# A change to a kernel

A Trainium2 kernel in Tile. Each change is traced through the code before it is run; then its result is given, and at the end why.

## The inputs

From the reference program:

~~~python
D_MODEL = 1024
BATCH = 1
SEQ = 256
DEPTH = 1
D_MIX = 1024
FOX_HEADS = 6
FOX_HEAD_DIM = 64
FOX_WIDTH = FOX_HEADS * FOX_HEAD_DIM
Q_BLOCK = 128
GLA_HEADS = 4
GLA_DV = 96
GLA_DK = 48
GLA_KWIDTH = GLA_HEADS * GLA_DK
GLA_VWIDTH = GLA_HEADS * GLA_DV
GLA_GATE_RANK = 16
GLA_GATE_TAU = 16.0
GLA_CHUNK = 64
POOL_WINDOWS = (2, 4, 8, 16)
POOL_GROUP = 64
POOL_WIDTH = len(POOL_WINDOWS) * POOL_GROUP
IN_SPLITS = (FOX_WIDTH, FOX_WIDTH, FOX_WIDTH, FOX_HEADS,
             GLA_KWIDTH, GLA_KWIDTH, GLA_VWIDTH, GLA_VWIDTH, GLA_GATE_RANK,
             POOL_WIDTH)
IN_OFFSETS = tuple(int(o) for o in np.cumsum(IN_SPLITS)[:-1])
N_IN = sum(IN_SPLITS)
FORGET_OFFSET = 3 * FOX_WIDTH
N_EXPERTS = 32
TOP_K = 4
D_EXPERT = 1024
SWIGLU_ALPHA = 1.702
SWIGLU_LIMIT = 7.0
MOE_BLOCK = 256
N_MOD = 6
LN_EPS = 1e-5
RMS_EPS = 1e-6
DEEPNORM_ALPHA = (2 * DEPTH) ** 0.25
DEEPNORM_BETA = (8 * DEPTH) ** -0.25
kernel_name = 'hybrid_fox_gla_pool_moe_deepnorm'
~~~

The reference program's inputs, by name, type and shape:

~~~text
x: float32 [1, 256, 1024]
c: float32 [1, 1024]
w_ada: float32 [1, 1024, 6144]
b_ada: float32 [1, 6144]
w_in: float32 [1, 1024, 2582]
b_in: float32 [1, 2582]
gla_w_a2: float32 [1, 16, 192]
gla_b_a: float32 [1, 192]
gla_norm_g: float32 [1, 384]
pool_w: float32 [1, 4, 64, 64]
pool_scale: float32 [1, 256]
w_out: float32 [1, 1024, 1024]
ln1_g: float32 [1, 1024]
ln1_b: float32 [1, 1024]
w_router: float32 [1, 1024, 32]
b_router: float32 [1, 32]
w_gate_up: float32 [1, 32, 1024, 2048]
b_gate_up: float32 [1, 32, 2048]
w_down: float32 [1, 32, 1024, 1024]
b_down: float32 [1, 32, 1024]
ln2_g: float32 [1, 1024]
ln2_b: float32 [1, 1024]
~~~

## The kernel

This version passes the check below.

~~~python
from contextlib import ExitStack
import numpy as np
import concourse.bass as bass
import concourse.tile as tile
from concourse import mybir
from concourse._compat import with_exitstack
F32 = mybir.dt.float32
BF16 = mybir.dt.bfloat16
I32 = mybir.dt.int32
U32 = mybir.dt.uint32
AF = mybir.ActivationFunctionType
OP = mybir.AluOpType
AX = mybir.AxisListType
PSUM = bass.MemoryType.PSUM
P = 128
D = 1024
KT = D // P
S = 256
TT = S // P
NE = 32
TOPK = 4
DE = 1024
CAP = 64
NA, NB = 5, 3
PAIR_MORE = 6
FH, FD = 6, 64
GH, GK, GV = 4, 48, 96
GKW, GVW = GH * GK, GH * GV
RANK = 16
TAU = 16.0
CH = 64
WINS = (2, 4, 8, 16)
PG = 64
ALPHA = 2.0 ** 0.25
LIMIT = 7.0
SW_ALPHA = 1.702
LN_EPS = 1e-5
RMS_EPS = 1e-6
NEG = -1e30
C_FQ, C_FK, C_FV, C_FF = 0, 384, 768, 1152
C_GQ, C_GK, C_GV, C_GR, C_GA, C_PU = 1158, 1350, 1542, 1926, 2310, 2326
N_IN = 2582
O_FV, O_FF, O_GQ, O_GK, O_GA, O_PU, O_GV, O_GR, ZN = 0, 384, 390, 582, 774, 790, 1046, 1430, 1814
W1, W2, Z1 = 1520, 1926, 1024
K_ID, K_E4, K_TRIC, K_AFTC, K_TRII, K_TRIS, K_MASK, K_IOTA = 0, 128, 256, 384, 512, 768, 896, 1152
K_E32, K_I4, K_BAND = 1216, 1248, 1280
K_END = K_BAND + 4 * 384
R_G1, R_G2, R_L1G, R_L1B, R_L2G, R_L2B, R_END = 0, 2, 4, 6, 8, 10, 12
def shape_constants():
    k = np.zeros((P, K_END), np.float32)
    i = np.arange(P)
    a, b = i[:, None], i[None, :]
    same = (a // CH) == (b // CH)
    k[:, K_ID:K_ID + P] = a == b
    k[:, K_TRIC:K_TRIC + P] = same & (a <= b)
    k[:, K_AFTC:K_AFTC + P] = same & (a > b)
    k[:, K_TRII:K_TRII + P] = a <= b
    k[:, K_TRII + P:K_TRII + 2 * P] = 1.0
    k[:, K_TRIS:K_TRIS + P] = a < b
    k[:, K_MASK + P:K_MASK + 2 * P] = np.where(b <= a, 0.0, NEG)
    k[:, K_IOTA:K_IOTA + CAP] = 1.0 + np.arange(CAP)
    k[:, K_E32:K_E32 + NE] = np.arange(NE)
    k[:, K_E4:K_E4 + P] = i[:, None] % 32 == 0
    k[:, K_I4:K_I4 + NE] = i[:, None] % 32 == np.arange(NE)
    s = np.arange(S)
    for w, win in enumerate(WINS):
        band = ((s[None, :] - a >= 0) & (s[None, :] - a < win)) / np.minimum(s + 1, win)[None, :]
        band = band - (s[None, :] == a)
        late = ((b - a >= 0) & (b - a < win)) / float(win) - (a == b)
        k[:, K_BAND + w * 384:K_BAND + w * 384 + S] = band
        k[:, K_BAND + w * 384 + S:K_BAND + (w + 1) * 384] = late
    return k
def by_twos(v):
    return v.reshape(D // 256, P, 2).transpose(0, 2, 1).reshape(-1)
def packed_columns(c, b_ada, b_in, pool_scale, ln1_g, ln1_b, b_router):
    b = b_ada[0]
    v = [b[:3 * D], by_twos(b[3 * D:4 * D]), by_twos(b[4 * D:5 * D]), b[5 * D:], b_in[0, :C_FV], pool_scale[0], c[0],
         by_twos(ln1_g[0]), by_twos(ln1_b[0]), np.pad(b_router[0], (0, P - NE))]
    return np.ascontiguousarray(np.concatenate(v).reshape(-1, P).T)
def packed_biases(b_in, gla_b_a, gla_norm_g):
    b = b_in[0]
    return np.concatenate([b[C_FV:C_GV], b[C_GA:], b[C_GV:C_GA], gla_b_a[0], gla_norm_g[0]])
def packed_rows(b_ada, ln1_g, ln1_b, ln2_g, ln2_b):
    v = [b_ada[0, 2 * D:3 * D], b_ada[0, 5 * D:], ln1_g[0], ln1_b[0], ln2_g[0], ln2_b[0]]
    return np.concatenate([np.concatenate(v).reshape(R_END, 512), np.zeros((32 - R_END, 512), np.float32)])
@with_exitstack
def block_kernel(ctx: ExitStack, tc, x, w_ada, w_in, gla_w_a2, pool_w, w_out, w_router, w_gate_up, b_gate_up,
                 w_down, b_down, cols, biases, rows, consts, out):
    nc = tc.nc
    V, A, G, T, SY = nc.vector, nc.scalar, nc.gpsimd, nc.tensor, nc.sync
    const = ctx.enter_context(tc.tile_pool(name="const", bufs=1))
    rings = [ctx.enter_context(tc.tile_pool(name="ring", bufs=NA))]
    turn = [0]
    def ring_tile(name):
        i = 0
        if len(rings) > 1:
            i = int(turn[0] % (NA + NB) >= NA)
            turn[0] += 1
        return rings[i].tile([P, 4096], F32, tag="w", name=name)
    def twos(a, k):
        return a[..., k // 2 * 256 + k % 2:k // 2 * 256 + 256:2]
    def mm(o, l, r, start, stop, **kw):
        T.matmul(o, l, r, start=start, stop=stop, skip_group_check=True, **kw)
    colv = const.tile([P, 81], F32, name="colv")
    A.dma_start(colv, cols)
    kc = const.tile([P, K_BAND], F32, name="kc")
    A.dma_start(kc[:, 0:2 * P], consts[:, 0:2 * P])
    ident = kc[:, K_ID:K_ID + P]
    trii = kc[:, K_TRII:K_TRII + 2 * P]
    ones = kc[:, K_TRII + P:K_TRII + 2 * P]
    iota1 = kc[:, K_IOTA:K_IOTA + CAP]
    n1 = const.tile([P, TT, D], F32, name="n1")
    xs = n1
    hA = const.tile([P, KT], F32, name="hA")
    hB = const.tile([P, KT], F32, name="hB")
    posm = const.tile([P, TT, NE], F32, name="posm")
    gat = const.tile([P, TT, NE], F32, name="gat")
    gT = const.tile([NE, S], F32, name="gT")
    cond = const.tile([P, KT], F32, name="cond")
    cnti = const.tile([P, NE + 1], I32, name="cnti")
    g2p = const.tile([P, D], F32, name="g2p")
    row3 = const.tile([96, 512], BF16, name="row3")
    bg3 = const.tile([96, 4, 512], BF16, name="bg3")
    sel = const.tile([96, NE], BF16, name="sel")
    def add_row(o, r, n, start):
        mm(o, sel[:, r:r + 1].to_broadcast([96, P]), row3[:, :n], start, True)
    half = const.tile([P, 8], F32, name="half")
    V.memset(half, -0.5)
    def rsqrt(o, var, scale, eps, n, pool, name):
        t = pool.tile([P, 8], F32, tag="rsq", name=name)
        V.tensor_scalar(t[:, :n], var, scale, eps, op0=OP.mult, op1=OP.add)
        G.tensor_tensor(o, t[:, :n], half[:, :n], op=OP.pow)
    def layer_norm_stats(st, pool, name):
        mv = pool.tile([P, 2], F32, tag=f"mv{name}", name=f"mv{name}")
        V.bn_aggr(mv, st.rearrange("p a b -> p (a b)"))
        rs = pool.tile([P, 1], F32, tag=f"rs{name}", name=f"rs{name}")
        rsqrt(rs, mv[:, 1:2], 1.0, LN_EPS, 1, pool, f"rt{name}")
        return mv[:, 0:1], rs
    with tc.tile_pool(name="early", bufs=1) as ea, tc.tile_pool(name="late", bufs=1, side="right") as la_, \
            tc.tile_pool(name="pps", bufs=4, space=PSUM) as pps:
        def bank(name, tag="b"):
            return pps.tile([P, 512], F32, tag=tag, name=name)
        ada, wz1 = [], []
        def load_ada1(cc):
            t = ring_tile(f"ada1_{cc}")
            if cc == 0:
                t = t.rearrange("p (a k s n) -> p a k s n", a=2, k=KT, s=2)
                ada.append(t.rearrange("p a k s n -> p a k (s n)"))
                return [lambda a=a: [SY.dma_start(t[:, a, :, h], w_ada[0, :, h * D + a * P:h * D + (a + 1) * P]
                                                  .rearrange("(k p) n -> p k n", p=P)) for h in range(2)]
                        for a in range(2)]
            t = t.rearrange("p (k s n) -> p k s n", k=KT, s=2)
            for h in range(2):
                SY.dma_start(t[:, :, h], w_ada[0, :, h * D + cc * 256:h * D + (cc + 1) * 256]
                             .rearrange("(k p) n -> p k n", p=P))
            ada.append(t.rearrange("p k s n -> p k (s n)"))
        def load_z1(k):
            if k % 2 == 0:
                wz1.append(ring_tile(f"wz1_{k // 2}")[:, 0:2 * (C_FV + Z1)].rearrange("p (k n) -> p k n", k=2))
            t = wz1[-1][:, k % 2]
            SY.dma_start(t[:, 0:W1], w_in[0, k * P:(k + 1) * P, 0:W1])
            SY.dma_start(t[:, W1:], w_in[0, k * P:(k + 1) * P, C_GA:])
        def load_cols(j, nm):
            ts = []
            for i in range(2):
                t = ring_tile(f"{nm}_{i}").rearrange("p (k n) -> p k n", n=D)
                SY.dma_start(t, w_ada[0, i * 512:(i + 1) * 512, j * D:(j + 1) * D].rearrange("(k p) n -> p k n", p=P))
                ts.append(t)
            return ts
        first_ada = load_ada1(0)
        xv = x[0].rearrange("(t p) d -> p t d", p=P)
        first_ada[0]()
        SY.dma_start(xs[:, :, 0:256], xv[:, :, 0:256])
        load_z1(0)
        SY.dma_start(xs[:, :, 256:], xv[:, :, 256:])
        first_ada[1]()
        load_ada1(1)
        load_z1(1)
        SY.dma_start(kc[:, 2 * P:], consts[:, 2 * P:K_BAND])
        rowf = la_.tile([96, 512], F32, tag="kin", name="rowf")
        for j in range(3):
            SY.dma_start(rowf[32 * j:32 * j + 32], rows)
        load_z1(2)
        load_ada1(2)
        load_z1(3)
        load_z1(4)
        load_ada1(3)
        for k in range(5, KT):
            load_z1(k)
        bgf = []
        for h in range(2):
            bgf.append(la_.tile([96, 2, 512], F32, tag=("acc", "g1p")[h], name=f"bgf{h}"))
            for j in range(3):
                SY.dma_start(bgf[h][32 * j:32 * j + 32], b_gate_up[0, 16 * h:16 * h + 16]
                             .rearrange("(g e) (c n) -> (e c) g n", g=2, c=4))
        zb = ea.tile([P, ZN + GKW + GVW], F32, name="zb")
        SY.dma_start(zb, biases.partition_broadcast(P))
        wa2 = ea.tile([RANK, GKW], F32, name="wa2")
        SY.dma_start(wa2, gla_w_a2[0])
        bandt = ea.tile([P, 4, 384], F32, tag="s1", name="bandt")
        SY.dma_start(bandt, consts[:, K_BAND:].rearrange("p (w n) -> p w n", w=4))
        pw = ea.tile([P, 2, PG], F32, name="pw")
        SY.dma_start(pw, pool_w[0].rearrange("(a b) c d -> (b c) a d", b=2))
        wr = la_.tile([P, KT, NE], F32, name="wr")
        wz2 = []
        def load_z2(i):
            c0, c1 = ((W1, W2), (W2, C_GA))[i]
            wz2.append(ring_tile(f"wz2_{i}")[:, 0:KT * (c1 - c0)].rearrange("p (k n) -> p k n", k=KT))
            SY.dma_start(wz2[i], w_in[0, :, c0:c1].rearrange("(k p) n -> p k n", p=P))
        load_z2(0)
        ada_m = [load_cols(3, "adam0")]
        load_z2(1)
        ada_m.append(load_cols(4, "adam1"))
        wo = {}
        for i, ks in enumerate(((0, 1, 2, 6), (7, 3, 4, 5))):
            t = ring_tile(f"wo{i}").rearrange("p (k n) -> p k n", n=D)
            for j, k in enumerate(ks):
                wo[k] = t[:, j]
            j, k = (0, 0) if i == 0 else (1, 3)
            SY.dma_start(t[:, j:j + 3], w_out[0, k * P:(k + 3) * P, :].rearrange("(k p) n -> p k n", p=P))
            j, k = (3, 6) if i == 0 else (0, 7)
            SY.dma_start(t[:, j], w_out[0, k * P:(k + 1) * P, :])
        SY.dma_start(wr.rearrange("p (i k) n -> p i k n", k=2), w_router[0].rearrange("(i p k) n -> p i k n", p=P, k=2))
        ada_g1 = load_cols(2, "adag1")
        ada_g2 = load_cols(5, "adag2")
        G.tensor_copy(sel, kc[0:96, K_I4:K_I4 + NE])
        def three_terms(o, a):
            G.tensor_copy(o, a)
            for j in range(2):
                for r in range(j + 1, 3):
                    r = slice(32 * r, 32 * r + 32)
                    G.tensor_sub(a[r], a[r], o[r])
                    G.tensor_copy(o[r], a[r])
        three_terms(row3, rowf)
        for h in range(2):
            three_terms(bg3[:, 2 * h:2 * h + 2], bgf[h])
        V.tensor_scalar(colv[:, 8:16], colv[:, 8:16], 1.0, None, op0=OP.add)
        V.tensor_scalar(colv[:, 32:40], colv[:, 32:40], 1.0, None, op0=OP.add)
        A.activation(cond, colv[:, 56:64], AF.Sigmoid)
        V.tensor_mul(cond, cond, colv[:, 56:64])
        hT = la_.tile([P, KT, S], F32, tag="hT", name="hT")
        m1 = la_.tile([P, 2, KT], F32, name="m1")
        def grouped(b, w, n):
            for k in range(KT):
                g = slice(32 * (k // 2), 32 * (k // 2) + 32)
                mm(b[g, 0:n], cond[:, k:k + 1].to_broadcast([P, 32]), w(k), k % 2 == 0, k % 2 == 1)
        e4 = kc[:, K_E4:K_E4 + P]
        def modulate(k0, n):
            nm = f"{k0}"
            w = ada[k0 // 2]
            part = la_.tile([P, 512], F32, tag="part", name=f"part{nm}")
            if k0 < 4:
                b = bank(f"pp{nm}")
                grouped(b, lambda k: w[:, k0, k] if n == 1 else w[:, k], 2 * n * P)
                A.copy(part[:, 0:2 * n * P], b[:, 0:2 * n * P])
            else:
                V.tensor_scalar(part, w[:, 0], cond[:, 0:1], None, op0=OP.mult)
                for k in range(1, KT):
                    V.scalar_tensor_tensor(part, w[:, k], cond[:, k:k + 1], part, op0=OP.mult, op1=OP.add)
            b = bank(f"pm{nm}")[:, 0:8 * n].rearrange("p (s k m) -> p s k m", s=2, k=n)
            for q in range(2 * n):
                mm(b[:, q // n, q % n], part[:, q * P:(q + 1) * P], (e4 if k0 < 4 else ones)[:, 0:4], True, True)
            V.tensor_add(m1[:, :, k0:k0 + n], b[:, :, :, 0],
                         colv[:, 0:16].rearrange("p (s k) -> p s k", s=2)[:, :, k0:k0 + n])
            for k in range(k0, k0 + n):
                if k % 2:
                    A.activation(hT[:, k], hT[:, k], AF.Identity, bias=m1[:, 0, k:k + 1], scale=m1[:, 1, k:k + 1])
                else:
                    V.tensor_scalar(hT[:, k], hT[:, k], m1[:, 1, k:k + 1], m1[:, 0, k:k + 1], op0=OP.mult, op1=OP.add)
        def tokens_to_columns(q, tag):
            b = bank(f"xT{q}", tag).rearrange("p (k s) -> p k s", k=2)
            for kk in range(2):
                for t in range(TT):
                    T.transpose(b[:, kk, t * P:(t + 1) * P], xs[:, t, (2 * q + kk) * P:(2 * q + kk + 1) * P], ident)
            if q % 2:
                A.copy(hT[:, 2 * q:2 * q + 2], b)
            else:
                V.tensor_copy(hT[:, 2 * q:2 * q + 2], b)
        tokens_to_columns(0, "z")
        modulate(0, 1)
        pqk = [bank(f"pqk{i}").rearrange("p (a s) -> p a s", a=2) for i in range(3)]
        pzt = [[bank(f"pz{t}{n}", "z") for n in range(2)] for t in range(TT)]
        for k in range(KT):
            w = wz1[k // 2][:, k % 2]
            for m in range(6):
                mm(pqk[m // 2][:, m % 2], w[:, m * P:(m + 1) * P], hT[:, k], k == 0 and m % 2 == 0, k == KT - 1)
            if k == 0:
                modulate(1, 1)
                tokens_to_columns(1, "b")
            elif k == 1:
                modulate(2, 2)
                tokens_to_columns(2, "b")
            elif k in (2, 4):
                modulate(k + 2, 2)
                if k == 2:
                    tokens_to_columns(3, "b")
            for t in range(TT):
                for n in range(2):
                    mm(pzt[t][n], hT[:, k, t * P:(t + 1) * P], w[:, C_FV + n * 512:C_FV + (n + 1) * 512],
                       k == 0, k == KT - 1)
        z1 = ea.tile([P, TT, O_GV], F32, name="z1")
        z2 = la_.tile([P, TT, ZN - O_GV], F32, name="z2")
        a = W1 - C_FV
        for t in range(TT):
            V.tensor_add(z1[:, t, 512:a], pzt[t][1][:, 0:a - 512], zb[:, 512:a])
            V.tensor_add(z1[:, t, O_GA:O_GV], pzt[t][1][:, a - 512:], zb[:, O_GA:O_GV])
            V.tensor_add(z1[:, t, 0:512], pzt[t][0], zb[:, 0:512])
        u_ff = z1[:, :, O_FF:O_FF + FH]
        u_gq = z1[:, :, O_GQ:O_GQ + GKW]
        u_gk = z1[:, :, O_GK:O_GK + GKW]
        u_ga = z1[:, :, O_GA:O_GA + RANK]
        z_fv = z1[:, :, O_FV:O_FF]
        z_gv = z2[:, :, 0:GVW]
        z_gr = z2[:, :, GVW:]
        qz = ea.tile([P, FH, S], F32, tag="qz", name="qz")
        kz = ea.tile([P, FH, S], F32, tag="kz", name="kz")
        G.memset(qz, 0.0)
        G.memset(kz, 0.0)
        for m in range(6):
            for h2 in range(2):
                r = slice(64 * h2, 64 * h2 + 64)
                bias = colv[r, 48 + m:49 + m]
                src = pqk[m // 2][r, m % 2]
                if m < 3:
                    V.tensor_scalar(qz[r, 2 * m + h2], src, bias, FD ** -0.5, op0=OP.add, op1=OP.mult)
                else:
                    A.activation(kz[r, 2 * (m - 3) + h2], src, AF.Identity, bias=bias)
        def second_part(n):
            c0, c1 = ((W1, W2), (W2, C_GA))[n]
            for t in range(TT):
                b = bank(f"pz2{t}{n}", "z")
                for k in range(KT):
                    mm(b[:, :c1 - c0], hT[:, k, t * P:(t + 1) * P], wz2[n][:, k], k == 0, k == KT - 1)
                if n == 0:
                    o = C_GV - W1
                    V.tensor_add(z1[:, t, O_GA - o:O_GA], b[:, :o], zb[:, O_GA - o:O_GA])
                    V.tensor_add(z2[:, t, 0:GVW], b[:, o:c1 - c0], zb[:, O_GV:O_GR])
                else:
                    V.tensor_add(z2[:, t, GVW:], b[:, :c1 - c0], zb[:, O_GR:ZN])
        lin = ea.tile([P, TT, FH + GKW], F32, name="lin")
        gaT = ea.tile([RANK, S], F32, name="gaT")
        b = bank("gaT")
        for t in range(TT):
            T.transpose(b[:RANK, t * P:(t + 1) * P], u_ga[:, t], ident)
        V.tensor_copy(gaT, b[:RANK, :S])
        b = bank("pla").rearrange("p (t n) -> p t n", t=TT)
        for t in range(TT):
            mm(b[:, t, :GKW], gaT[:, t * P:(t + 1) * P], wa2, True, True)
        V.tensor_add(lin[:, :, FH:], b[:, :, :GKW], zb[:, None, ZN:ZN + GKW].to_broadcast([P, TT, GKW]))
        V.tensor_copy(lin[:, :, 0:FH], u_ff)
        lab = ea.tile([P, TT, FH + GKW], F32, name="lab")
        neg = ea.tile([P, TT, FH + GKW], F32, tag="tmp", name="neg")
        V.tensor_scalar(neg, lin, 0.0, None, op0=OP.min)
        V.scalar_tensor_tensor(lab, neg, 2.0, lin, op0=OP.mult, op1=OP.subtract)
        A.activation(lab, lab, AF.Exp)
        A.activation(lab, lab, AF.Ln, bias=1.0)
        V.tensor_sub(lab, neg, lab)
        ls = lab[:, :, 0:FH]
        la = lin[:, :, FH:]
        V.tensor_scalar(la, lab[:, :, FH:], 1.0 / TAU, None, op0=OP.mult)
        second_part(0)
        lsp = ea.tile([P, TT, FH // 2, 65], F32, tag="s0", name="lsp")
        G.memset(lsp, 0.0)
        for h2 in range(2):
            V.tensor_scalar(lsp[:, :, :, 64 * (1 - h2)], ls[:, :, h2:FH:2], -1.0, None, op0=OP.mult)
        V.memset(qz[64:65, 0:FH:2], 1.0)
        V.memset(qz[0:1, 1:FH:2], 1.0)
        for ms in ((0, 1), (2,)):
            b = bank(f"pF{ms[0]}")[:, 0:len(ms) * S].rearrange("p (m s) -> p m s", s=S)
            for j, m in enumerate(ms):
                mm(b[:65, j], lsp[:, 0, m], trii, j == 0, False)
                mm(b[:65, j, P:], lsp[:, 1, m], trii[:, :P], False, True)
            h = 2 * ms[0]
            V.tensor_copy(kz[64:65, h:h + 2 * len(ms):2], b[64:65])
            A.copy(kz[0:1, h + 1:h + 2 * len(ms):2], b[0:1])
        b = bank("pFq")
        mm(b[:, 0:FH], trii[:, :P], ls[:, 0], True, True)
        mm(b[:, FH:2 * FH], ones, ls[:, 0], True, False)
        mm(b[:, FH:2 * FH], trii[:, :P], ls[:, 1], False, True)
        Fq = ea.tile([P, 2 * FH], F32, name="Fq")
        V.tensor_copy(Fq, b[:, :2 * FH])
        oT = la_.tile([P, KT, S], F32, name="oT")
        pm = ea.tile([P, 2, S], F32, tag="pm", name="pm")
        for a in range(2):
            b = bank(f"pp{a}")
            for j in range(2):
                w = 2 * a + j
                r = slice(64 * j, 64 * j + 64)
                u = z1[:, :, O_PU + w * PG:O_PU + (w + 1) * PG]
                mm(b[r, :S], u[:, 0], bandt[:, w, 0:S], True, False)
                mm(b[r, P:S], u[:, 1], bandt[:, w, S:384], False, True)
            A.copy(pm[:, a], b[:, :S])
        for a in range(2):
            b = bank(f"pq{a}")
            for j in range(2):
                r = slice(64 * j, 64 * j + 64)
                mm(b[r, :S], pw[r, a], pm[r, a], True, True)
            V.tensor_scalar(oT[:, 6 + a], b[:, :S], colv[:, 54 + a:55 + a], None, op0=OP.mult)
        ss = [ea.tile([P, FH, P], F32, tag="s0", name="sc0"), ea.tile([P, FH, S], F32, tag="s1", name="sc1")]
        for t in range(TT):
            n = (t + 1) * P
            s = ss[t]
            for h in range(FH):
                b = bank(f"ps{t}_{h}")
                mm(b[:, :n], qz[:, h, t * P:(t + 1) * P], kz[:, h, :n], True, True)
                V.scalar_tensor_tensor(s[:, h], b[:, :n], Fq[:, t * FH + h:t * FH + h + 1],
                                       kc[:, K_MASK + S - n:K_MASK + S], op0=OP.add, op1=OP.add)
            mx = ea.tile([P, FH], F32, tag="mx", name=f"mx{t}")
            V.tensor_reduce(mx, s, axis=AX.X, op=OP.max, negate=True)
            sm = ea.tile([P, FH], F32, tag="sm", name=f"sm{t}")
            for h in range(FH):
                A.activation(s[:, h], s[:, h], AF.Exp, bias=mx[:, h:h + 1], accum_out=sm[:, h:h + 1])
            V.reciprocal(sm, sm)
            V.tensor_mul(s, s, sm[:, :, None].to_broadcast([P, FH, n]))
        def padded(name):
            t = la_.tile([P, TT, GH, 64], F32, tag=name, name=name)
            G.memset(t, 0.0)
            return t
        eb, qin, kin, kout = padded("eb"), padded("qin"), padded("kin"), padded("kout")
        tmp = ea.tile([P, TT, GKW], F32, tag="tmp", name="tmp")
        def heads(a):
            return a.rearrange("p t (h d) -> p t h d", h=GH)
        pb = bank("pb").rearrange("p (t n) -> p t n", t=TT)
        pa = bank("pa").rearrange("p (t n) -> p t n", t=TT)
        for t in range(TT):
            mm(pb[:, t, :GKW], kc[:, K_TRIC:K_TRIC + P], la[:, t], True, True)
        for t in range(TT):
            mm(pa[:, t, :GKW], kc[:, K_AFTC:K_AFTC + P], la[:, t], True, True)
        for t in range(TT):
            A.activation(eb[:, t, :, :GK], pb[:, t, :GKW].rearrange("p (h d) -> p h d", h=GH), AF.Exp)
        A.activation(tmp, pb[:, :, :GKW], AF.Exp, scale=-1.0)
        V.tensor_mul(kin[:, :, :, :GK], heads(u_gk), heads(tmp))
        tmp2 = ea.tile([P, TT, GKW], F32, tag="pm", name="tmp2")
        A.activation(tmp2, pa[:, :, :GKW], AF.Exp)
        V.tensor_mul(kout[:, :, :, :GK], heads(u_gk), heads(tmp2))
        for t in range(TT):
            V.scalar_tensor_tensor(qin[:, t, :, :GK], u_gq[:, t].rearrange("p (h d) -> p h d", h=GH), GK ** -0.5,
                                   eb[:, t, :, :GK], op0=OP.mult, op1=OP.mult)
        def tr_pairs(src, name, kind="ends"):
            d = la_.tile([P, {"split": GH}.get(kind, 2), S if kind != "ends" else S // CH], F32, name=name)
            b = bank(f"p{name}").rearrange("p (a s) -> p a s", a=2)
            for a in range(2):
                for t in range(TT):
                    T.transpose(b[:, a, t * P:(t + 1) * P], src[:, t, 2 * a:2 * a + 2, :].rearrange("p h d -> p (h d)"), ident)
            if kind == "split":
                G.memset(d, 0.0)
                V.tensor_copy(d[0:64, 0:GH:2], b[0:64])
                A.copy(d[64:P, 1:GH:2], b[64:P])
            else:
                V.tensor_copy(d, b if kind == "all" else b[:, :, CH - 1::CH])
            return d
        ebT, qT, kT = tr_pairs(eb, "ebT"), tr_pairs(qin, "qT", "split"), tr_pairs(kin, "kT", "all")
        second_part(1)
        m2 = la_.tile([P, 2, KT], F32, name="m2")
        for j in range(2):
            acc = la_.tile([P, D], F32, tag=("acc", "g1p")[j], name=f"accm{j}")
            A.mul(acc, ada_m[j][0][:, 0], cond[:, 0:1])
            for k in range(1, KT):
                V.scalar_tensor_tensor(acc, ada_m[j][k // 4][:, k % 4], cond[:, k:k + 1], acc, op0=OP.mult, op1=OP.add)
            b = bank(f"pcol{j}", "z")[:, 0:32].rearrange("p (q m) -> p q m", q=8)
            for q in range(8):
                mm(b[:, q], twos(acc, q), ones[:, 0:4], True, True)
            V.tensor_add(m2[:, j], b[:, :, 0], colv[:, 24 + 8 * j:32 + 8 * j])
        V.tensor_mul(hA, m2[:, 1], colv[:, 64:72])
        V.tensor_mul(hB, m2[:, 1], colv[:, 72:80])
        V.tensor_add(hB, hB, m2[:, 0])
        for m in range(3):
            po = bank(f"po{m}")
            for h2 in range(2):
                h = 2 * m + h2
                b = bank(f"ppT{h}")
                T.transpose(b[:, 0:P], ss[0][:, h], ident)
                for k in range(2):
                    T.transpose(b[:, (1 + k) * P:(2 + k) * P], ss[1][:, h, k * P:(k + 1) * P], ident)
                pT = ea.tile([P, 384], F32, tag=f"pT{h2}", name=f"pT{h}")
                A.copy(pT, b[:, :384])
                r = slice(64 * h2, 64 * h2 + 64)
                hd = slice(h * FD, (h + 1) * FD)
                mm(po[r, 0:S], z_fv[:, 0, hd], pT[:, 0:S], True, False)
                mm(po[r, P:S], z_fv[:, 1, hd], pT[:, S:384], False, True)
            V.tensor_copy(oT[:, m], po[:, :S])
        sg = ea.tile([P, TT, GVW], F32, tag="kz", name="sg")
        A.activation(sg, z_gr, AF.Sigmoid)
        V.tensor_mul(sg, sg, z_gr)
        V.tensor_mul(sg, sg, zb[:, None, ZN + GKW:].to_broadcast([P, TT, GVW]))
        st = {}
        sts = ea.tile([P, 2, 3, 192], F32, tag="qz", name="sts")
        for a in range(2):
            for n in range(3):
                t, r0 = n // 2, (n % 2) * CH
                b = bank(f"kv{a}{n}")
                mm(b[:, :192], kout[r0:r0 + CH, t, 2 * a:2 * a + 2, :].rearrange("p h d -> p (h d)"),
                   z_gv[r0:r0 + CH, t, a * 192:(a + 1) * 192], True, True)
                st[a, n + 1] = sts[:, a, n]
                if n == 0:
                    V.tensor_copy(st[a, 1], b[:, :192])
                else:
                    V.scalar_tensor_tensor(st[a, n + 1], st[a, n], ebT[:, a, n:n + 1], b[:, :192],
                                           op0=OP.mult, op1=OP.add)
        o_gla = la_.tile([P, TT, GVW], F32, name="o_gla")
        for t in range(TT):
            b = bank(f"at{t}").rearrange("p (h n) -> p h n", h=GH)
            at = la_.tile([P, GH, P], F32, tag=("eb", "kin")[t], name=f"at{t}")
            G.memset(at, 0.0)
            for h in range(GH):
                mm(b[:, h], kT[:, h // 2, t * P:(t + 1) * P], qT[:, h, t * P:(t + 1) * P], True, True)
            V.copy_predicated(at, kc[:, None, K_TRIC:K_TRIC + P].bitcast(U32).to_broadcast([P, GH, P]), b)
            po = bank(f"pg{t}")
            for h in range(GH):
                hv = slice(h * GV, (h + 1) * GV)
                mm(po[:, hv], at[:, h], z_gv[:, t, hv], True, False)
                for cc in range(2):
                    n = 2 * t + cc
                    if n:
                        mm(po[cc * CH:(cc + 1) * CH, hv], qT[:, h, n * CH:(n + 1) * CH],
                           st[h // 2, n][:, (h % 2) * GV:(h % 2 + 1) * GV], False, True)
            sq = la_.tile([P, 512], F32, tag="part", name=f"sq{t}")[:, 0:GVW]
            A.activation(sq, po[:, :GVW], AF.Square)
            ms = la_.tile([P, GH], F32, tag="ms", name=f"ms{t}")
            V.tensor_reduce(ms, sq.rearrange("p (h d) -> p h d", h=GH), axis=AX.X, op=OP.add)
            rs = la_.tile([P, GH], F32, tag="rsg", name=f"rsg{t}")
            rsqrt(rs, ms, 1.0 / GV, RMS_EPS, GH, la_, f"rtg{t}")
            og = o_gla[:, t].rearrange("p (h d) -> p h d", h=GH)
            V.tensor_mul(og, po[:, :GVW].rearrange("p (h d) -> p h d", h=GH), rs[:, :, None].to_broadcast([P, GH, GV]))
            V.tensor_mul(o_gla[:, t], o_gla[:, t], sg[:, t])
        g1p = la_.tile([P, D], F32, tag="g1p", name="g1p")
        for ts, acc in ((ada_g1, la_.tile([P, D], F32, tag="acc", name="acc1")), (ada_g2, g2p)):
            V.tensor_scalar(acc, ts[0][:, 0], cond[:, 0:1], None, op0=OP.mult)
            for k in range(1, KT):
                V.scalar_tensor_tensor(acc, ts[k // 4][:, k % 4], cond[:, k:k + 1], acc, op0=OP.mult, op1=OP.add)
            if acc is not g2p:
                for n in range(2):
                    b = bank(f"pg1{n}")
                    mm(b, ones, acc[:, n * 512:(n + 1) * 512], True, False)
                    add_row(b, R_G1 + n, 512, False)
                    V.tensor_scalar(g1p[:, n * 512:(n + 1) * 512], b, 1.0, None, op0=OP.add)
        py = [[bank(f"py{t}{n}", "z") for n in range(2)] for t in (1, 0)][::-1]
        for t in range(TT):
            for n in range(2):
                for i, k in enumerate((0, 1, 2, 6, 7)):
                    mm(py[t][n], oT[:, k, t * P:(t + 1) * P], wo[k][:, n * 512:(n + 1) * 512], i == 0, False)
        for t in range(TT):
            b = bank(f"tg{t}").rearrange("p (j s) -> p j s", j=4)
            for j in range(3):
                T.transpose(b[:, j], o_gla[:, t, j * P:(j + 1) * P], ident)
            A.copy(oT[:, 3:6, t * P:(t + 1) * P], b[:, 0:3])
        h2T = la_.tile([P, KT, S], F32, tag="hT", name="h2T")
        lgp = la_.tile([P, S], F32, tag="qin", name="lgp")
        lg = la_.tile([P, TT, NE], F32, name="lg")
        top = la_.tile([P, TT, 8], F32, name="top")
        tix = la_.tile([P, TT, 8], U32, name="tix")
        txf = la_.tile([P, TT, 8], F32, name="txf")
        ntop = la_.tile([P, TT], F32, name="ntop")
        ge = la_.tile([P, TT, TOPK], F32, name="ge")
        gs = la_.tile([P, TT], F32, name="gs")
        msel = la_.tile([P, TT, NE], F32, name="msel")
        oh = []
        for t in range(TT):
            st6 = la_.tile([P, 2, 6], F32, tag="st", name=f"st{t}")
            for n in range(2):
                for k in (3, 4, 5):
                    mm(py[t][n], oT[:, k, t * P:(t + 1) * P], wo[k][:, n * 512:(n + 1) * 512], False, k == 5)
                y = xs[:, t, n * 512:(n + 1) * 512]
                yg = la_.tile([P, 512], F32, tag="part", name=f"yg{t}{n}")
                V.tensor_mul(yg, py[t][n], g1p[:, n * 512:(n + 1) * 512])
                V.scalar_tensor_tensor(y, y, ALPHA, yg, op0=OP.mult, op1=OP.add)
                V.bn_stats(st6[:, n], y)
            mu, rs = layer_norm_stats(st6, la_, f"a{t}")
            nmr = la_.tile([P, 1], F32, tag="nmr", name=f"nmr{t}")
            V.scalar_tensor_tensor(nmr, mu, -1.0, rs, op0=OP.mult, op1=OP.mult)
            A.activation(n1[:, t, 0:512], xs[:, t, 0:512], AF.Identity, bias=nmr, scale=rs)
            V.tensor_scalar(n1[:, t, 512:], xs[:, t, 512:], mu, rs, op0=OP.subtract, op1=OP.mult)
            for q in range(2):
                b = bank(f"ph{t}{q}").rearrange("p (j s) -> p j s", j=4)
                for j in range(4):
                    k = 4 * q + j
                    T.transpose(b[:, j], twos(n1[:, t], k), ident)
                for j in range(4):
                    k = 4 * q + j
                    o = h2T[:, k, t * P:(t + 1) * P]
                    if j % 2:
                        A.activation(o, b[:, j], AF.Identity, bias=hB[:, k:k + 1], scale=hA[:, k:k + 1])
                    else:
                        V.tensor_scalar(o, b[:, j], hA[:, k:k + 1], hB[:, k:k + 1], op0=OP.mult, op1=OP.add)
            b = bank(f"plg{t}")
            for k in range(KT):
                g = slice(32 * (k // 2), 32 * (k // 2) + 32)
                mm(b[g, :P], wr[:, k], h2T[:, k, t * P:(t + 1) * P], k % 2 == 0, k % 2 == 1)
            V.tensor_scalar(lgp[:, t * P:(t + 1) * P], b[:, :P], colv[:, 80:81], None, op0=OP.add)
            b = bank(f"plt{t}")
            mm(b[:, 0:NE], lgp[:, t * P:(t + 1) * P], kc[:, K_I4:K_I4 + NE], True, True)
            V.tensor_copy(lg[:, t], b[:, 0:NE])
            V.max(top[:, t], lg[:, t])
            V.max_index(tix[:, t], top[:, t], lg[:, t])
            V.tensor_copy(txf[:, t], tix[:, t])
            oh.append(la_.tile([P, TOPK, NE], F32, tag=("kout", "oh1")[t], name=f"oh{t}"))
            V.tensor_tensor(oh[t], kc[:, None, K_E32:K_E32 + NE].to_broadcast([P, TOPK, NE]),
                            txf[:, t, :TOPK, None].to_broadcast([P, TOPK, NE]), op=OP.is_equal)
            V.tensor_reduce(msel[:, t], oh[t].rearrange("p j e -> p e j"), axis=AX.X, op=OP.add)
            b = bank(f"ppos{t}")
            if t:
                mm(b[:, 0:NE], ones, msel[:, 0], True, False)
            mm(b[:, 0:NE], kc[:, K_TRIS:K_TRIS + P], msel[:, t], t == 0, True)
            V.scalar_tensor_tensor(posm[:, t], b[:, 0:NE], 1.0, msel[:, t], op0=OP.add, op1=OP.mult)
        def finish_routing():
            for t in range(TT):
                V.tensor_scalar(ntop[:, t:t + 1], top[:, t, 0:1], -1.0, None, op0=OP.mult)
                A.activation(ge[:, t], top[:, t, :TOPK], AF.Exp, bias=ntop[:, t:t + 1], accum_out=gs[:, t:t + 1])
                V.reciprocal(gs[:, t:t + 1], gs[:, t:t + 1])
                V.tensor_scalar(ge[:, t], ge[:, t], gs[:, t:t + 1], None, op0=OP.mult)
                V.tensor_mul(oh[t], oh[t], ge[:, t, :, None].to_broadcast([P, TOPK, NE]))
                V.tensor_reduce(gat[:, t], oh[t].rearrange("p j e -> p e j"), axis=AX.X, op=OP.add)
            b = bank("pcnt")
            for t in range(TT):
                mm(b[:, 0:NE], ones, msel[:, t], t == 0, t == TT - 1)
            V.tensor_copy(cnti[:, 0:NE], b[:, 0:NE])
            V.tensor_reduce(cnti[:, NE:NE + 1], b[:, 0:NE], axis=AX.X, op=OP.max)
            b = bank("pgT")
            for t in range(TT):
                T.transpose(b[:NE, t * P:(t + 1) * P], gat[:, t], ident)
            V.tensor_copy(gT, b[:NE, :S])
        finish_routing()
    rings.append(ctx.enter_context(tc.tile_pool(name="ring2", bufs=NB, reuse_waits="tile")))
    eps = ctx.enter_context(tc.tile_pool(name="eps", bufs=1, space=PSUM, reuse_waits="tile"))
    mps = ctx.enter_context(tc.tile_pool(name="mps", bufs=2, space=PSUM, reuse_waits="tile"))
    wk = ctx.enter_context(tc.tile_pool(name="wk", bufs=2, side="right", reuse_waits="tile"))
    one = ctx.enter_context(tc.tile_pool(name="one", bufs=1, side="right", reuse_waits="tile"))
    bdn = one.tile([NE, D], F32, tag="row", name="bdn")
    A.dma_start(bdn, b_down[0])
    def load_up(e, i):
        t = ring_tile(f"g{e}_{i}").rearrange("p (k n) -> p k n", n=2 * DE)
        SY.dma_start(t, w_gate_up[0, e, i * 256:(i + 1) * 256, :].rearrange("(p k) n -> p k n", p=P))
        return [t[:, k] for k in range(2)]
    def load_down(e, i):
        t = ring_tile(f"d{e}_{i}").rearrange("p (k n) -> p k n", n=D)
        SY.dma_start(t, w_down[0, e, i * 512:(i + 1) * 512, :].rearrange("(p k) n -> p k n", p=P))
        return [t[:, k] for k in range(4)]
    def load_last(e, i):
        t = ring_tile(f"d{e}_{i}").rearrange("p (a k n) -> p a k n", a=2, k=4)
        h = 4 if i == 0 else 2
        for k in range(0, 4, h):
            for a in range(2):
                SY.dma_start(t[:, a, k:k + h], w_down[0, e, a * 512:(a + 1) * 512, i * 512:(i + 1) * 512]
                             .rearrange("(p k) n -> p k n", p=P)[:, k:k + h])
        return [t[:, a, k] for a in range(2) for k in range(4)]
    jobs = []
    late = None
    for e in range(NE):
        if e == 2 * PAIR_MORE:
            jobs, late = jobs + late, None
        jobs += [("up", e, load_up, (e, i)) for i in range(4)] + (late or [])
        late = [("down", e, load_down if e + 1 < NE else load_last, (e, i)) for i in range(2)]
    jobs += late
    loaded = {}
    done = [0]
    def load_next():
        kind, e, f, a = jobs[done[0]]
        loaded.setdefault((kind, e), []).extend(f(*a))
        done[0] += 1
    def weights(kind, e):
        while len(loaded.get((kind, e), ())) < KT:
            load_next()
        return loaded.pop((kind, e))
    def dispatch(pcol, gcol, nm):
        pp = wk.tile([P, TT, 2, CAP], F32, tag="pp", name=f"pp{nm}")
        for t in range(TT):
            V.tensor_tensor(pp[:, t], pcol[:, t, :, None].to_broadcast([P, 2, CAP]),
                            iota1[:, None, :].to_broadcast([P, 2, CAP]), op=OP.is_equal)
        xg = wk.tile([P, KT, P], F32, tag="xg", name=f"xg{nm}")
        bs = [mps.tile([P, 4, P], F32, tag="m", name=f"pxg{nm}_{q}") for q in range(2)]
        for t in range(TT):
            for k in range(KT):
                mm(bs[k // 4][:, k % 4], twos(n1[:, t], k), pp[:, t].rearrange("p a s -> p (a s)"),
                   t == 0 and k % 4 == 0, t == TT - 1)
        for k in range(KT):
            if k % 2:
                A.activation(xg[:, k], bs[k // 4][:, k % 4], AF.Identity, bias=hB[:, k:k + 1], scale=hA[:, k:k + 1])
            else:
                V.tensor_scalar(xg[:, k], bs[k // 4][:, k % 4], hA[:, k:k + 1], hB[:, k:k + 1], op0=OP.mult, op1=OP.add)
        def gates(m=None):
            pg = wk.tile([P, TT, 2, CAP], F32, tag="pg", name=f"pg{nm}")
            r = slice(0, 2) if m is None else slice(m, m + 1)
            for t in range(TT):
                V.tensor_tensor(pg[:, t], pp[:, t, r].to_broadcast([P, 2, CAP]),
                                gcol[:, t, r, None].to_broadcast([P, 2, CAP]), op=OP.mult)
            b = mps.tile([P, S], F32, tag="m", name=f"psg{nm}")
            for t in range(TT):
                T.transpose(b[:, t * P:(t + 1) * P], pg[:, t].rearrange("p a s -> p (a s)"), ident)
            sg = wk.tile([P, S], F32, tag="sgt", name=f"sg{nm}_{m}")
            A.copy(sg, b)
            return sg
        return xg, gates
    def gate_up(xg, m, up, bias, nm, between=None):
        gu = eps.tile([P, 2, 512], F32, tag="gu", name=f"gu{nm}")
        for k in range(KT):
            if k == KT // 2:
                for kind in range(2):
                    for hf in range(2):
                        one_of, rows_of = bias(2 * kind + hf)
                        mm(gu[hf * 64:(hf + 1) * 64, kind], one_of.to_broadcast([one_of.shape[0], CAP]), rows_of,
                           False, False)
            for kind in range(2):
                w = up(k, kind)
                for hf in range(2):
                    mm(gu[hf * 64:(hf + 1) * 64, kind], xg[:, k, m * CAP:(m + 1) * CAP], w[:, hf * 512:(hf + 1) * 512],
                       k == 0, k == KT - 1)
            if between and k % 2:
                between(k // 2)
        g = wk.tile([P, 512], F32, tag="g", name=f"g_{nm}")
        V.tensor_scalar(g, gu[:, 0], LIMIT, None, op0=OP.min)
        l = wk.tile([P, 512], F32, tag="l", name=f"l_{nm}")
        V.tensor_scalar(l, gu[:, 1], LIMIT, -LIMIT, op0=OP.min, op1=OP.max)
        s = wk.tile([P, 512], F32, tag="s", name=f"s_{nm}")
        A.activation(s, g, AF.Sigmoid, scale=SW_ALPHA)
        V.scalar_tensor_tensor(l, l, 1.0, g, op0=OP.add, op1=OP.mult)
        V.tensor_mul(l, l, s)
        return l
    def turned(act, nm):
        b = mps.tile([P, 4, P], F32, tag="m", name=f"paT{nm}")
        for j in range(4):
            T.transpose(b[:, j], act[:, j::4], ident)
        aT = wk.tile([P, 4, P], F32, tag="aT", name=f"aT{nm}")
        V.tensor_copy(aT, b)
        return aT
    def down_sums(aT, m, dn, nm):
        b = mps.tile([P, 512], F32, tag="m", name=f"py{nm}")
        for f in range(KT):
            w = dn(f)
            for n in range(2):
                mm(b[n * 64:(n + 1) * 64], aT[:, f % 4, (f // 4) * 64:(f // 4) * 64 + 64],
                   w[:, n * 512:(n + 1) * 512], f == 0, f == KT - 1)
        return b
    def down(aT, m, dn, yb, nm):
        b = down_sums(aT, m, dn, nm)
        for n in range(2):
            r = slice(n * 64, (n + 1) * 64)
            V.tensor_mul(yb[m * CAP:(m + 1) * CAP, n * 512:(n + 1) * 512], b[r], g2p[r, n * 512:(n + 1) * 512])
    ya = [eps.tile([P, 2, 512], F32, name=f"ya{t}") for t in range(TT)]
    def combine(sg, yb, first=False):
        for t in range(TT):
            for n in range(2):
                mm(ya[t][:, n], sg[:, t * P:(t + 1) * P], yb[:, n * 512:(n + 1) * 512], first, True)
    def more_slots():
        top_count = nc.values_load(cnti[0:1, NE:NE + 1], min_val=0, max_val=S)
        with tc.If(top_count > CAP):
            with tc.For_i(0, NE, 1) as e:
                n_e = nc.values_load(cnti[0:1, bass.ds(e, 1)], min_val=0, max_val=S)
                for pair in range(2):
                    with tc.If(n_e > CAP * (1 + 2 * pair)):
                        nm = f"x{pair}"
                        pc2 = one.tile([P, TT, 2], F32, tag="pc2", name=f"pc2{nm}")
                        gc2 = one.tile([P, TT, 2], F32, tag="gc2", name=f"gc2{nm}")
                        bx = one.tile([4, 512], F32, tag="bx", name=f"bx{nm}")
                        SY.dma_start(bx, b_gate_up[0, bass.ds(e, 1), :].rearrange("o (c n) -> (o c) n", c=4))
                        for m in range(2):
                            V.tensor_scalar(pc2[:, :, m:m + 1], posm[:, :, bass.ds(e, 1)],
                                            -float(CAP * (1 + 2 * pair + m)), None, op0=OP.add)
                            V.tensor_copy(gc2[:, :, m:m + 1], gat[:, :, bass.ds(e, 1)])
                        xg, gates = dispatch(pc2, gc2, nm)
                        sg = gates()
                        yb = wk.tile([P, D], F32, tag="yb", name=f"yb{nm}")
                        for m in range(2):
                            def up(k, kind):
                                t = one.tile([P, D], F32, tag="row", name=f"xu{nm}{m}_{k}_{kind}")
                                SY.dma_start(t, w_gate_up[0, bass.ds(e, 1), k // 2 * 256:k // 2 * 256 + 256,
                                                          kind * DE:(kind + 1) * DE]
                                             .rearrange("o (p k) n -> (o p) k n", k=2)[:, k % 2])
                                return t
                            def dn(f):
                                t = one.tile([P, D], F32, tag="row", name=f"xd{nm}{m}_{f}")
                                SY.dma_start(t, w_down[0, bass.ds(e, 1), f // 4 * 512:f // 4 * 512 + 512, :]
                                             .rearrange("o (p k) n -> (o p) k n", k=4)[:, f % 4])
                                return t
                            act = gate_up(xg, m, up, lambda c4: (ident[0:4, c4:c4 + 1], bx), f"{nm}{m}")
                            down(turned(act, f"{nm}{m}"), m, dn, yb, f"{nm}{m}")
                        combine(sg, yb)
    def last_scale():
        for n in range(2):
            o = g2p[:, n * 512:(n + 1) * 512]
            b = mps.tile([P, 512], F32, tag="m", name=f"pg2{n}")
            mm(b, ones, o, True, False)
            add_row(b, R_G2 + n, 512, False)
            V.tensor_scalar(o, b, 1.0, None, op0=OP.add)
    def residual(n):
        o = one.tile([P, TT, 512], F32, tag="row", name=f"res{n}")
        for i, r in enumerate((R_L1G, R_L1B)):
            b = mps.tile([P, 512], F32, tag="m", name=f"pl{i}{n}")
            add_row(b, r + n, 512, True)
            for t in range(TT):
                if i == 0:
                    V.scalar_tensor_tensor(o[:, t], n1[:, t, n * 512:(n + 1) * 512], ALPHA, b, op0=OP.mult, op1=OP.mult)
                else:
                    V.scalar_tensor_tensor(o[:, t], b, ALPHA, o[:, t], op0=OP.mult, op1=OP.add)
        for t in range(TT):
            mm(ya[t][:, n], ident, o[:, t], False, True)
    lnw = [n1[:, 0], n1[:, 1]]
    def last_norm_row(q):
        i, n = divmod(q, 2)
        b = mps.tile([P, 512], F32, tag="m", name=f"pln{i}{n}")
        add_row(b, (R_L2G, R_L2B)[i] + n, 512, True)
        A.copy(lnw[i][:, n * 512:(n + 1) * 512], b)
    NP = NE // 2
    def slots(i):
        return dispatch(posm[:, :, 2 * i:2 * i + 2], gat[:, :, 2 * i:2 * i + 2], str(i))
    def bias_of(e):
        g, r = e // 8, e % 8 * 4
        return lambda c4: (sel[:, r + c4:r + c4 + 1], bg3[:, g])
    def finish_down():
        e, aT, yb = waiting.pop()
        wd = weights("down", e)
        down(aT, e % 2, lambda f: wd[f], yb, str(e))
    disp = {0: slots(0)}
    waiting, pairs, sgl = [], [], []
    for e in range(NE):
        i, m = divmod(e, 2)
        if m == 0:
            if i == PAIR_MORE:
                finish_down()
                while done[0] < 12 * i + NA + NB:
                    load_next()
                combine(*pairs.pop())
                more_slots()
                tc.no_sync_barrier()
                disp[i] = slots(i)
            xg, gates = disp.pop(i)
            yb = wk.tile([P, D], F32, tag="yb", name=f"yb{i}")
        wu = weights("up", e)
        act = gate_up(xg, m, lambda k, kind: wu[k][:, kind * DE:(kind + 1) * DE], bias_of(e), str(e),
                      last_norm_row if e + 2 == NE else None)
        if e == 0:
            last_scale()
            V.tensor_mul(bdn, bdn, g2p[0:NE])
        if i + 1 == NP:
            sgl.append(gates(m))
        elif m == 0:
            sg = gates()
        elif i + 1 != PAIR_MORE:
            disp[i + 1] = slots(i + 1)
        if m == 1 and pairs:
            combine(*pairs.pop(), first=i == 1)
            if i == 3:
                for t in range(TT):
                    for n in range(2):
                        mm(ya[t][:, n], gT[:, t * P:(t + 1) * P], bdn[:, n * 512:(n + 1) * 512], False, True)
        if e + 1 == NE:
            wd = weights("down", e - 1)
            b = down_sums(waiting.pop()[1], 0, lambda f: wd[f], str(e - 1))
        elif waiting:
            finish_down()
        if e in (2 * PAIR_MORE + 4, 2 * PAIR_MORE + 8):
            residual(e // 4 - PAIR_MORE // 2 - 1)
        waiting.append((e, turned(act, str(e)), yb))
        if m == 1:
            pairs.append((sg, yb))
    yh = wk.tile([P, 512], F32, tag="g", name="yh")
    for n in range(2):
        r = slice(n * 64, (n + 1) * 64)
        V.tensor_mul(yh[r], b[r], g2p[r, n * 512:(n + 1) * 512])
    for t in range(TT):
        for n in range(2):
            r = slice(n * 64, (n + 1) * 64)
            mm(ya[t][:, n], sgl[0][r, t * P:(t + 1) * P], yh[r], False, True)
    e, aT, _ = waiting.pop()
    st6 = [one.tile([P, 2, 6], F32, tag=f"st{t}", name=f"st6{t}") for t in range(TT)]
    yl = wk.tile([P, D], F32, tag="yb", name="yl")
    for n in range(2):
        while len(loaded.get(("down", e), ())) < KT * (n + 1):
            load_next()
        wd = loaded[("down", e)][KT * n:]
        b = mps.tile([P, 512], F32, tag="m", name=f"pyl{n}")
        for k in range(4):
            for a in range(2):
                mm(b[a * 64:(a + 1) * 64], aT[:, k, a * 64:a * 64 + 64], wd[4 * a + k], k == 0, k == 3)
        o = slice(n * 512, (n + 1) * 512)
        V.tensor_mul(yl[:, o], b, g2p[:, o])
        for t in range(TT):
            mm(ya[t][:, n], sgl[1][:, t * P:(t + 1) * P], yl[:, o], False, True)
        for t in range(TT):
            V.bn_stats(st6[t][:, n], ya[t][:, n])
    mv = one.tile([P, TT, 2], F32, tag="mvb", name="mvb")
    for t in range(TT):
        V.bn_aggr(mv[:, t], st6[t].rearrange("p a b -> p (a b)"))
    rs = one.tile([P, TT], F32, tag="rsb", name="rsb")
    rsqrt(rs, mv[:, :, 1], 1.0, LN_EPS, TT, one, "rtb")
    stats = [(mv[:, t, 0:1], rs[:, t:t + 1]) for t in range(TT)]
    r = [wk.tile([P, D], F32, tag="xg", name=f"r{t}") for t in range(TT)]
    for t in range(TT):
        for n in range(2):
            o = slice(n * 512, (n + 1) * 512)
            V.scalar_tensor_tensor(r[t][:, o], ya[t][:, n], stats[t][0], lnw[0][:, o], op0=OP.subtract, op1=OP.mult)
    for t in range(TT):
        for n in range(2):
            o, b = r[t][:, n * 512:(n + 1) * 512], lnw[1][:, n * 512:(n + 1) * 512]
            if t == 0:
                A.mul(o, o, stats[t][1])
                V.tensor_add(o, o, b)
            else:
                V.scalar_tensor_tensor(o, o, stats[t][1], b, op0=OP.mult, op1=OP.add)
            (SY, A)[n].dma_start(out[0, t * P:(t + 1) * P, n * 512:(n + 1) * 512], o)
_INS = ["x", "w_ada", "w_in", "gla_w_a2", "pool_w", "w_out", "w_router", "w_gate_up", "b_gate_up", "w_down", "b_down"]
def laid_out(**a):
    r = {n: np.ascontiguousarray(a[n]) for n in _INS}
    r["cols"] = packed_columns(*(np.asarray(a[n]) for n in ("c", "b_ada", "b_in", "pool_scale", "ln1_g", "ln1_b", "b_router")))
    r["biases"] = packed_biases(*(np.asarray(a[n]) for n in ("b_in", "gla_b_a", "gla_norm_g")))
    r["rows"] = packed_rows(*(np.asarray(a[n]) for n in ("b_ada", "ln1_g", "ln1_b", "ln2_g", "ln2_b")))
    r["consts"] = shape_constants()
    return r
def kernel(**inputs):
    import concourse.bacc as bacc
    from concourse.bass_utils import run_bass_kernel_spmd
    nc = bacc.Bacc("TRN2", target_bir_lowering=False, num_devices=1)
    arrays, args = {}, []
    for name, a in laid_out(**inputs).items():
        arrays[f"in_{name}"] = a
        args.append(nc.dram_tensor(f"in_{name}", a.shape, mybir.dt.from_np(a.dtype), kind="ExternalInput").ap())
    args.append(nc.dram_tensor("out_0", (1, S, D), F32, kind="ExternalOutput").ap())
    with tile.TileContext(nc) as tc:
        block_kernel(tc, *args)
    r = run_bass_kernel_spmd(nc, [arrays], core_ids=[0])
    return r.results[0]["out_0"]
~~~

## The check

Each version is built for the chip and then run in the instruction-level simulator with its race detector on. The run must end, and the outputs must be finite and agree with the reference within bounds. A version can fail by a data race, a semaphore race, a deadlock, NaN or inf, wrong values, a read of memory that it has not written, or a refusal by the build. The simulator fills memory that was never written with NaN and refuses most reads of bytes that still belong to an earlier tile. Tile gives a tile its slot at its first write; tiles of one tag take their slots in the order in which the code first writes them, while other ready work may be reordered; a deadlock over slots is found when the kernel is built.

## Change 1, to the kernel above

~~~diff
--- before.py
+++ after.py
@@ -22,7 +22,6 @@
 DE = 1024
 CAP = 64
 NA, NB = 5, 3
-PAIR_MORE = 6
 FH, FD = 6, 64
 GH, GK, GV = 4, 48, 96
 GKW, GVW = GH * GK, GH * GV
@@ -646,8 +645,6 @@
     jobs = []
     late = None
     for e in range(NE):
-        if e == 2 * PAIR_MORE:
-            jobs, late = jobs + late, None
         jobs += [("up", e, load_up, (e, i)) for i in range(4)] + (late or [])
         late = [("down", e, load_down if e + 1 < NE else load_last, (e, i)) for i in range(2)]
     jobs += late
@@ -736,10 +733,10 @@
             r = slice(n * 64, (n + 1) * 64)
             V.tensor_mul(yb[m * CAP:(m + 1) * CAP, n * 512:(n + 1) * 512], b[r], g2p[r, n * 512:(n + 1) * 512])
     ya = [eps.tile([P, 2, 512], F32, name=f"ya{t}") for t in range(TT)]
-    def combine(sg, yb, first=False):
+    def combine(sg, yb):
         for t in range(TT):
             for n in range(2):
-                mm(ya[t][:, n], sg[:, t * P:(t + 1) * P], yb[:, n * 512:(n + 1) * 512], first, True)
+                mm(ya[t][:, n], sg[:, t * P:(t + 1) * P], yb[:, n * 512:(n + 1) * 512], False, True)
     def more_slots():
         top_count = nc.values_load(cnti[0:1, NE:NE + 1], min_val=0, max_val=S)
         with tc.If(top_count > CAP):
@@ -814,41 +811,34 @@
     for e in range(NE):
         i, m = divmod(e, 2)
         if m == 0:
-            if i == PAIR_MORE:
-                finish_down()
-                while done[0] < 12 * i + NA + NB:
-                    load_next()
-                combine(*pairs.pop())
-                more_slots()
-                tc.no_sync_barrier()
-                disp[i] = slots(i)
             xg, gates = disp.pop(i)
             yb = wk.tile([P, D], F32, tag="yb", name=f"yb{i}")
         wu = weights("up", e)
         act = gate_up(xg, m, lambda k, kind: wu[k][:, kind * DE:(kind + 1) * DE], bias_of(e), str(e),
                       last_norm_row if e + 2 == NE else None)
-        if e == 0:
+        if e == 1:
             last_scale()
             V.tensor_mul(bdn, bdn, g2p[0:NE])
+            for t in range(TT):
+                for n in range(2):
+                    mm(ya[t][:, n], gT[:, t * P:(t + 1) * P], bdn[:, n * 512:(n + 1) * 512], True, True)
+            for n in range(2):
+                residual(n)
+            more_slots()
+            tc.no_sync_barrier()
         if i + 1 == NP:
             sgl.append(gates(m))
         elif m == 0:
             sg = gates()
-        elif i + 1 != PAIR_MORE:
+        else:
             disp[i + 1] = slots(i + 1)
         if m == 1 and pairs:
-            combine(*pairs.pop(), first=i == 1)
-            if i == 3:
-                for t in range(TT):
-                    for n in range(2):
-                        mm(ya[t][:, n], gT[:, t * P:(t + 1) * P], bdn[:, n * 512:(n + 1) * 512], False, True)
+            combine(*pairs.pop())
         if e + 1 == NE:
             wd = weights("down", e - 1)
             b = down_sums(waiting.pop()[1], 0, lambda f: wd[f], str(e - 1))
         elif waiting:
             finish_down()
-        if e in (2 * PAIR_MORE + 4, 2 * PAIR_MORE + 8):
-            residual(e // 4 - PAIR_MORE // 2 - 1)
         waiting.append((e, turned(act, str(e)), yb))
         if m == 1:
             pairs.append((sg, yb))
~~~

### Trace

1. The hunks in order.
- `PAIR_MORE` is removed, and so are its uses in the job list and the loop.
- Job list: the early flush of `late` at e=12 goes. This touches the order of ring tiles of tag "w" (`ring` 5 slots, `ring2` 3 slots).
- `combine` always has start False. This touches the four `ya` banks.
- Main loop: the block at `i == PAIR_MORE` goes. At e=1, after `gate_up`, come `last_scale`, the `bdn` scaling, the `gT @ bdn` matmuls with start True, both `residual` calls, `more_slots()` and the barrier. `slots(i + 1)` now runs for every odd e below 30. This touches `g2p`, `bdn`, the `one` tag "row" (1 slot), the `wk` tags pp, xg, pg, sgt, yb, g, l, s, aT (2 slots each), `mps` "m" (2 slots) and `eps` "gu" (1 slot).

2. Is `g2p` finished before its first use? `last_scale()` moves to e=1. The first `finish_down()` also runs at e=1, since `waiting` is empty at e=0, and it stands after `last_scale()` in the code. The `down` calls in `more_slots` also follow it. `V.tensor_mul(bdn, bdn, g2p[0:NE])` comes directly after `last_scale()`, so every reader sees the scaled values.

3. Do the `ya` sums start correctly? Each `ya[t]` is [128, 2, 512] fp32, two banks, so `ya[t][:, n]` is one whole bank. The first write is now `mm(ya[t][:, n], gT[...], bdn[...], True, True)`: K=32, M=128, N=512, fp32 operands in SBUF. By the Trainium skill, page "PSUM — Partial Sum Buffer", a first matmul clears the written-bits of its bank on the quadrants it writes and sets them on its own columns. Here that is all four quadrants and all 512 columns. The same page states that matmuls complete in program order and that the last-matmul flag has no effect. The `residual` and `combine` matmuls with start False therefore add. `gT` is written in `finish_routing`, and `bdn` by its DMA.

4. The "row" tag, one slot. The order is `bdn` (last read by the step 3 matmuls), `res0`, `res1`, then `xu`/`xd` inside the block. Each tile's readers are written before the next tile's first write, so the chain resolves. `residual` reads `n1` at e=1. `last_norm_row` overwrites `n1` only at e=30, after `slots(15)` at e=29, so `n1` is still intact.

5. Job order. The jobs run up0 (0-3), up1 (4-7), down0 (8-9), up2 (10-13), down1 (14-15), and so on. At e=1, `done` is 8 when `more_slots()` is reached, which fills the 5+3 slots. The four up0 tiles are released by `gate_up` at e=0 and the four up1 tiles at e=1. `weights("down", 0)` then loads jobs 8-9, with `turn` 8 and 9 going to `ring`. At e=12, up12 precedes down11, as for every other expert. At e=31, down30 and `load_last` are untouched. The block allocates no ring tile, so the removed `load_next()` loop was only a prefetch.

6. Which `wk` tiles are live across `more_slots()`? In the old position, `finish_down()` and `combine(*pairs.pop())` ran first and `slots(i)` came after, so the tiles of the previous pair were all consumed. The new position has these:
- pp0: read by the dispatch matmuls and by `gates()` at e=0. Released.
- xg0: last read by `gate_up` at e=1. Released.
- pg0 and `g`, `s` of e=0 and e=1: consumed inside their functions.
- sg0 (tag sgt): made at e=0, read by `combine` at e=3. Live.
- yb0: created at e=0, first written by `finish_down` at e=1, after the block. It holds no slot during the block.
- `act` of e=1 (tag l): read by `turned(act, "1")` after the block. Live.
- aT0 (tag aT): in `waiting`, read by `finish_down` after the block. Live.

Three tags thus enter the block with one of two slots held by a tile whose reader is written after the block. A Tile `If` is scheduled as one unit, so those readers cannot run inside it.

7. Can tags l, aT and sgt run on one free slot inside the block? For pair 0, m=0: `l_x00` takes the free l slot and is released by the transposes in `turned`. `aTx00` takes the free aT slot and is released by the `down_sums` matmuls. For m=1, `l_x01` needs `l_x00` released and `aTx01` needs `aTx00` released, and both releases depend only on m=0 work. `sgx0` takes the free sgt slot until `combine(sg, yb)` of pair 0, and `sgx1` follows it. The slot comes at first write from whichever is free, so each chain is linear and no cycle forms for these tags. How the builder assigns slots across the loop back-edge and the nested `If` blocks is not in the printed lines, and the Trainium skill does not say.

8. Does the order of first writes in tag yb make a cycle? `yb0` is created before the block, `ybx0` and `ybx1` inside it. The code writes `ybx0`, `ybx1`, then `yb0`, then `yb1` (e=3, `finish_down` for expert 2). Order follows the writes, so the block never waits for `yb0`. After it, `yb0` is released by `combine` at e=3 before `yb1` is written, and `yl` finds a slot once yb13 is combined at e=29.

9. PSUM inside the block. `gu` of e=1 is released once `g` and `l` have read it, before the block. The "m" tiles from `last_scale` (pg20, pg21) and `residual` (pl00, pl10, pl01, pl11) are each read by VectorE straight after their matmuls, so both slots are free on entry. The total stays 2 (gu) + 4 (ya) + 2 (m) = 8 banks. No SBUF tag is added or enlarged.

10. The remaining trips. At e=1, after the block: `slots(1)` writes pp1 and xg1, `pairs` is empty, `finish_down` writes yb0 rows 0-63, and `pairs` gets (sg0, yb0). The main-loop name `sg` is still sg0, because `more_slots` assigns its own local `sg`. At e=2, `finish_down` writes rows 64-127 and `gates()` makes sg1, the second sgt slot. At e=3, `combine` reads a complete yb0. At e=11, `slots(6)` now runs while xg5 is released, and at e=13 pair 5 is combined. At e=31, pair 14 is combined, and pair 15 goes through `sgl` as before. Each pair is added once, the `bdn` term once, and `residual` once for n=0 and once for n=1.

11. Removed waits. The removed block carried only Tile-derived dependencies plus `tc.no_sync_barrier()`, which still follows `more_slots()`. `cnti`, `posm` and `gat` are written in the earlier phase, before the block reads them.

12. Weighing. No wrong value, unwritten read or bank overrun appears. The riskiest new feature is the block running while `act`, aT0 and sg0 each hold one of two slots, which would show as a deadlock at build if the block needed both. Step 7 closes it on the printed lines: `down(turned(act, ...), m, dn, yb, ...)` consumes each m's tiles before the next m writes its own, and `combine(sg, yb)` ends each pair. A slot deadlock remains the main residual risk, but the forecast is a pass.

Verdict before the run: it passes the check (chance of passing: 62 in 100).

### Result

The version deadlocked.

~~~text
DeadlockException: Deadlock detected!
Tile sgx0_None_1330 (needed by I-1258, BassTileConditionalBlock from kernel.py::742) is waiting for a slot of tag 'sgt' of pool 'wk' (bufs=2); only 1 of that tag's slots is held (by sg0_None_1147), but this control-flow block can't start until as many are free as its body uses.
If the tiles on a line above must be live at the same time, raise bufs= for their tag or give some of them another tag.
  line 907, in kernel: with tile.TileContext(nc) as tc:
~~~

## Trying a fix

The message says the conditional at line 742 cannot start until as many `sgt` slots are free as its body uses. The body writes `sgx0` and `sgx1`, so it needs both slots, but `sg0` holds one: `gates()` writes it at e=0 and `combine` reads it at e=3, after the block. The wait is circular because the change put `more_slots()` inside `if e == 1:`. Step 7 counted slots tile by tile, not per block. The same slip holds for `l`, kept by `act` of e=1, and `aT`, kept by aT0. A repair must retire all three first. Starting the block at e=2, after `finish_down()` and `combine`, does so without new SBUF. `slots(1)` must then follow the block, or pp1 and xg1 would be held.

~~~diff
--- before.py
+++ after.py
@@ -812,4 +812,10 @@
         i, m = divmod(e, 2)
         if m == 0:
+            if i == 1:
+                finish_down()
+                combine(*pairs.pop())
+                more_slots()
+                tc.no_sync_barrier()
+                disp[i] = slots(i)
             xg, gates = disp.pop(i)
             yb = wk.tile([P, D], F32, tag="yb", name=f"yb{i}")
@@ -825,11 +831,9 @@
             for n in range(2):
                 residual(n)
-            more_slots()
-            tc.no_sync_barrier()
         if i + 1 == NP:
             sgl.append(gates(m))
         elif m == 0:
             sg = gates()
-        else:
+        elif i:
             disp[i + 1] = slots(i + 1)
         if m == 1 and pairs:
~~~

Before the block, expert 1 is finished and pair 0 combined, so every two-slot tag of `wk` is free. `waiting` and `pairs` are empty at e=2 and refill normally; each pair is still added once, after the `bdn` matmuls start the sums. `finish_down()` loads jobs 10 to 15: up2 keeps three `ring` slots and one of `ring2`, and down1 fits the other two. A hidden ordering fault remains possible, but this order matches the passing kernel's. Chance of passing: 87 in 100.

The patched version passed the check.

The run confirms that the block builds and the results agree once expert 1 and pair 0 are finished before it; the patched version was not run on a chip. It cures the fault for the check. No run tested `l` or `aT` alone. The block starts later, at e=2, and `slots(1)` still follows it, now directly after the barrier. "A repair must retire all three first" is too strict: the message also allows more `bufs` or another tag. "This order matches the passing kernel's" holds for the calls around the block, but `while done[0] < 12 * i + NA + NB` was not restored.

## Why change 1 failed

The deciding rule comes from the message: a control-flow block waits at entry for as many free slots of a tag as its body uses. Reuse inside the body did not bring that number down to one here: `sgx0` is last read before `sgx1` is written, yet one free `sgt` slot was not enough.

Before the change these lines were protected by where the call stood. Under `if i == PAIR_MORE:`, `finish_down()` and `combine(*pairs.pop())` emptied the tags just before `more_slots()`, and `elif i + 1 != PAIR_MORE` with `disp[i] = slots(i)` kept the next pair's `pp` and `xg` tiles out until after it.

On a chip. The build stops while the instructions are being ordered, so no program exists and nothing reaches a chip.

The trace in hindsight. Step 6 correctly found sg0, `act` and aT0 live across the block. Step 7 then assumed that slots inside a conditional block are handed out one write at a time, as in straight-line code. It admitted that slot assignment across nested `If` blocks was not in the printed lines, yet step 12 said "Step 7 closes it on the printed lines".

Step 6 had also noted that the old position consumed the previous pair's tiles first. Step 11 weighed the removed block only for dependencies, and missed that its `finish_down()` and `combine(*pairs.pop())` emptied the tags. Step 7's clearance of `l` and `aT` rests on the same assumption; the patched version frees both along with `sgt`, so no run separates them. The job and pair counts in steps 5 and 10 hold.

To carry over. When a `tc.If` block is moved, count for each tag the slots that its body uses and the slots held on entry by tiles whose last reader is written after the block. Sequential reuse inside the body does not show that one free slot is enough.
